# A change to a kernel

A Trainium2 kernel in raw Bass. Each change is traced through the code before it is run; then its result is given, and at the end why.

## The inputs

From the reference program:

~~~python
D_MODEL = 1024
BATCH = 1
SEQ = 256
DEPTH = 2
GRID_W = 64
CTX_LEN = 256
EPS = 1e-6
F_FLOOR = 1e-20
N_MOD = 6
HG_WIDTH = 512
HG_HEADS = 4
HG_DIM = HG_WIDTH // HG_HEADS
CHUNK = 16
SC_WIDTH = 512
SC_HALF = SC_WIDTH // 2
CONV_W = 3
IN_COLS = 5 * HG_WIDTH + 3 * SC_WIDTH
SPLITS = tuple(HG_WIDTH * i for i in range(1, 6)) + (5 * HG_WIDTH + SC_WIDTH, 5 * HG_WIDTH + 2 * SC_WIDTH)
PEER_HEADS = 8
PEER_QDIM = 256
PEER_HALF = PEER_QDIM // 2
N_KEYS = 128
N_EXPERTS = N_KEYS * N_KEYS
PEER_TOPK = 16
PEER_BLOCK = 128
N_MIXERS = 3
N_LAYERS_A = (DEPTH + 2) // N_MIXERS
N_LAYERS_B = (DEPTH + 1) // N_MIXERS
N_LAYERS_C = DEPTH // N_MIXERS
HEAD_DIM = 64
N_HEADS = D_MODEL // (2 * HEAD_DIM)
V_HEAD_DIM = 2 * HEAD_DIM
Q_BLOCK = 128
ROPE_THETA = 10000.0
D_FF = 4 * D_MODEL
HYENA_EMB_DIM = 33
HYENA_FILTER_ORDER = 64
HYENA_SHORT_WIDTH = 3
HYENA_DECAY_TARGET = 1e-2
HYENA_FAST_DECAY_PCT = 0.3
HYENA_SLOW_DECAY_PCT = 1.5
CONV_WIDTH = 31
NORM_EPS = 1e-6
LN_EPS = 1e-5
def setup_inputs(seed=0):
    out = dict(first_inputs(seed))
    for name, value in second_inputs(seed + 1).items():
        if name != "x":
            out[name + "_2"] = value
    return out
def setup_inputs(seed=0):
    import zlib
    import numpy as np
    out = dict(_drawn_inputs(seed))
    spreads = {}
    factors = {'ctx': 15.378,
     'c_ctx': 6.63,
     'norm_mlp_post_2': 2.872,
     'attn_lambda_2': 8.0,
     'attn_subln_2': 21.499,
     'hy_b_in_2': 4.31,
     'hy_b_short_2': 5.367,
     'hy_filt_freq_2': 3.697,
     'hy_b_out_2': 64.0,
     'norm_mix_pre_2': 2.779,
     'norm_mix_post_2': 2.839}
    for name, (base, spread) in spreads.items():
        noise = np.random.default_rng([zlib.crc32(name.encode()), seed]).standard_normal(out[name].shape)
        drawn = base * np.exp(spread * noise) if base else spread * noise
        out[name] = jnp.asarray(drawn.astype(out[name].dtype))
    for name, factor in factors.items():
        out[name] = (out[name] * factor).astype(out[name].dtype)
    return out
~~~

## The kernel

This version passes the check below. Parts that the changes do not touch are left out, as marked.

~~~python
from contextlib import ExitStack
import itertools
import numpy as np
import concourse.bass as bass
from concourse import mybir
from concourse.alu_op_type import AluOpType as ALU
ACT = mybir.ActivationFunctionType
AX = mybir.AxisListType.X
F32 = mybir.dt.float32
F32R = mybir.dt.float32r
U32 = mybir.dt.uint32
U8 = mybir.dt.uint8
P = 128
T = 256
NT = T // P
D = 1024
KT = D // P
CW = 512
# ... lines 19 to 30 left out
FF = 4096
EMB, ORDER = 33, 64
SLOTS = 6
# ... lines 34 to 37 left out
        self.eng, self.sem, self.n = eng, sem, 0
    def do(self, ins):
        self.n += 1
        ins.then_inc(self.sem, 1)
    def settle(self):
        self.eng.wait_ge(self.sem, self.n)
class Linear:
    def __init__(self, src, n, g0, e0, gens, split, m0, count):
        self.src, self.n, self.g0, self.e0, self.gens = src, n, g0, e0, gens
        self.split, self.m0 = split, m0
        self.count = count
def program(nc, A, out):
# ... lines 50 to 56 left out
    def sem(name):
        return ctx.enter_context(nc.semaphore(name))
    with ctx:
        ring = sb("ring", [P, 2, KT, CW])
        xs = sb("xs", [P, NT, D])
        cs = sb("cs", [P, NT, D])
        hA, hB = sb("hA", [P, NT, D]), sb("hB", [P, NT, D])
        hT = sb("hT", [P, KT, T])
        vec = sb("vec", [P, 3, D])
        GAIN, SCALE, SHIFT = range(3)
        GATE = SCALE
        pgate = sb("pgate", [P, D])
# ... lines 69 to 78 left out
        stat = sb("stat", [P, 16])
        eps = sb("eps", [P, 1])
        ARENA = 27776
        arena = sb("arena", [P, ARENA])
        W_HI = 2 * (FF // P) * T + NT * D
        hT_hi, hT_lo = rounded("hT_hi", [P, KT, T], "hT"), rounded("hT_lo", [P, KT, T], "hB")
        w_lo = rounded("w_lo", [P, 2, KT, CW], "ring")
        w_hi = rounded("w_hi", [P, 2, KT, CW], "arena", W_HI)
        hid_hi = rounded("hid_hi", [P, FF // P, T], "arena")
        hid_lo = rounded("hid_lo", [P, FF // P, T], "arena", FF // P * T)
        ps = ctx.enter_context(nc.psum_tensor("ps", [P, 8, 512], F32))
        spectra = nc.dram_tensor("spectra", [2, T, D], F32, kind="Internal").ap()
# ... lines 91 to 106 left out
        QUARTERS = 4
# ... lines 108 to 110 left out
        tr_low = sem("tr_low")
        sq_done = sem("sq_done")
        hid_high = sem("hid_high")
        ring_done = sem("ring_done")
        bank_free = sem("bank_free")
# ... lines 116 to 121 left out
        vec_full = sem("vec_full")
        vec_used = sem("vec_used")
        normed = sem("normed")
# ... lines 125 to 138 left out
        resid = sem("resid")
# ... lines 140 to 163 left out
        tab_in = sem("tab_in")
# ... lines 165 to 178 left out
        hid = sem("hid")
# ... lines 180 to 183 left out
        f_sin = sem("f_sin")
        f_h = sem("f_h")
        f_taps = sem("f_taps")
        filt_in = sem("filt_in")
        spec_out = sem("spec_out")
        f_pm = sem("f_pm")
        k_mm = sem("k_mm")
        k_out = sem("k_out")
        vv_ready = sem("vv_ready")
        y_freq = sem("y_freq")
# ... lines 194 to 199 stand in the diff
        plan = []
        place = [0, 0]
        counts = {False: [0, 0], True: [0, 0]}
        def linear(src, n, gens=None, split=False):
# ... lines 204 to 213 left out
        def chunked(w, c0=0):
            v = w.rearrange("(k p) n -> p k n", p=P)
# ... lines 216 to 222 stand in the diff
            L_mod[l] = linear(chunked(A["w_mod4"][l]), 12)
        def plan_in(m, l, order, split=False):
# ... lines 225 to 246 left out
        L_ao = linear(chunked(A["attn_w_out"]), 2)
        L_up, L_down = {}, {}
        L_up[0] = linear(chunked(A["w_mlp_in"][0]), 8, split=True)
        L_down[0] = linear(chunked_deep(A["w_mlp_out"][0]), 8, 2, split=True)
        L_hin = linear(chunked(A["hy_w_in"]), 6, split=True)
# ... lines 252 to 257 stand in the diff
            return [(GAIN, g), (SHIFT, mod(l, who, j)), (SCALE, mod(l, who, j + 1))]
        X, C = 0, 1
        rows = {}
        rows["n_c0"] = pre(0, C, A["norm1_g"][0], 0)
# ... lines 262 to 274 left out
        rows["n_m0"] = pre(2, X, A["norm_mlp_pre"][0], 3)
        rows["m_0"] = [(GAIN, A["norm_mlp_post"][0]), (GATE, mod(2, X, 5))]
        rows["n_h"] = pre(3, X, A["norm_mix_pre"][1], 0)
        rows["o_1"] = [(GAIN, A["norm_mix_post"][1]), (GATE, mod(3, X, 2)), (SHIFT, A["hy_b_out"])]
# ... lines 279 to 286 stand in the diff
                continue
            total += 16 * len(rs)
            rows_in[name] = total
        norm_order = [s for s in rows if s[0] in "np" and s != "final"]
        norm_buf = {s: hB if s in ("n_x0", "p_x0", "n_x1", "n_kv") else hA for s in norm_order}
        norm_no = {s: j for j, s in enumerate(norm_order)}
        turn_no = {s: j for j, s in enumerate(
            ["n_c0", "p_c0", "n_x0", "p_x0", "n_x1", "n_c1", "p_x1", "n_kv", "kc", "n_q", "q", "kx", "ao",
             "n_m0", "n_h", "vv", "n_m1"])}
        parts_of = {"n_c0": L_in[0], "n_c1": L_in[2], "n_q": L_qkv,
# ... lines 297 to 303 stand in the diff
                (2, 0, 0, NSEL), (2, 1, 0, NSEL)]
        PEER_GATE = [mod(0, C, 5), mod(0, X, 5), mod(0, C, 5), mod(1, X, 5)]
        GATE_OF = [0, 0, 1, 1, 2, 3, 3]
        SELS = [(w, t, n, j) for j, (w, t, lo, hi) in enumerate(SEGS) for n in range(lo, hi)]
        SEG_END = list(itertools.accumulate(hi - lo for _, _, lo, hi in SEGS))
# ... lines 309 to 323 left out
        for k, at in zip(PICK_ORDER[1:5], (7, 11, 15, 19)):
            PICK_SLOTS[k] = [at, at + 1, at + 2, at + 2, at + 3]
        for k, at in zip(PICK_ORDER[5:13], (70, 87, 98, 109, 120, 131, 142, 153)):
            PICK_SLOTS[k] = [at + i for i in range(5)]
        for k, at in zip(PICK_ORDER[13:16], (160, 165, 170)):
            PICK_SLOTS[k] = [at + i for i in range(5)]
        for k, at in zip(PICK_ORDER[17:], (7, 20, 33, 46, 58, 68, 78)):
# ... lines 331 to 342 left out
        TIMES = {1: Times(12, 16, 21), 3: Times(PAIRS[3], PAIRS[3] + 3, PAIRS[3] + 5)}
# ... lines 344 to 380 left out
        a.at = MAIN
# ... lines 382 to 406 left out
        assert a.at <= W_HI
        a.at = W_HI
# ... lines 409 to 419 stand in the diff
        Kf = a.take(2, NT, D)
        dft = mod_io[:, :, :].rearrange("p a b -> p (a b)").rearrange("p (c t f) -> p c t f", c=2, t=NT)
        assert a.at >= 2 * (FF // P) * T
        idft = a.take(2, NT, T)
        assert a.at <= W_HI
        a.at = W_HI
        Vf = a.take(2, NT, D)
        vNat = a.take(NT, D)
        a.at = W_HI + 2 * KT * CW
        hyb = a.take(24)
        hysw = a.take(24, 3)
        hysb = a.take(24)
# ... lines 432 to 438 stand in the diff
        f_spec = arena[:, a.at:a.at + 4 * D].rearrange("p (c d) -> p c d", c=2)
# ... lines 440 to 458 left out
        N_ATT_TABS = len(att_tabs)
# ... lines 460 to 472 left out
        N_HY_TABS = len(hy_tabs)
# ... lines 474 to 486 left out
        def wall_at(eng, n):
            eng.drain().then_inc(wall, 1)
            eng.wait_ge(wall, 4 * (n + 1))
        @block.sync
        def _(sp):
# ... lines 492 to 508 left out
            def load_rows(name):
                if name in ALT_ROWS:
                    if name == "p_c0":
                        sp.wait_ge(ring_done, L_in[0].g0 + L_in[0].n + 2)
                    else:
                        sp.wait_ge(peer_out, 5)
# ... lines 515 to 520 stand in the diff
                    sp.dma_start(vec[:, row, :], src.partition_broadcast(P)).then_inc(vec_full, 16)
            def modulation(l):
                L = L_mod[l]
                with sp.Fori(0, L.n // 2) as i:
                    for u in range(2):
                        chunk(L, i * 2 + u, i, u)
                        sp.wait_ge(mod_stored[u], i * 16 + 16 * (6 * l + 1))
# ... lines 528 to 584 left out
            load_rows("o_0")
            weights(L_ao)
# ... lines 587 to 594 stand in the diff
            load_rows("n_m1")
            weights(L_up[1])
            load_rows("m_1")
            weights(L_down[1])
        @block.tensor
        def _(pe):
            pe.sem_inc(ring_done, 2)
            def enter(L, u, i=0, e=None):
                g = L.g0 + u
                if L.split:
                    pe.wait_ge(low_done, i * (2 * QUARTERS) + QUARTERS * (L.m0 + u + 1))
                else:
                    pe.wait_ge(ring_full[g % 2], i * 16 + 16 * L.count[u])
                if e is not None:
                    pe.wait_ge(bank_free, i * 2 + (e + 1))
                return g % 2
# ... lines 611 to 623 left out
            def split_products(out_, stationary, moving, first, last):
                pe.matmul(out_, stationary[0], moving[0], start=first, stop=False)
                pe.matmul(out_, stationary[0], moving[1], start=False, stop=False)
                return pe.matmul(out_, stationary[1], moving[0], start=False, stop=last)
            def split_tokens_chunk(s, e, lhs, k0, first, last):
                for t in range(NT):
                    for k in range(KT):
                        ts = slice(t * P, (t + 1) * P)
                        mm = split_products(ps[:, 2 * (e % 2) + t, :], [x[:, k0 + k, ts] for x in lhs],
                                            [w[:, s, k, :] for w in (w_hi, w_lo)], first and k == 0, last and k == KT - 1)
                mm.then_inc(ring_done, 1)
# ... lines 635 to 641 left out
            def features(L, rhs, c0=0):
                if L.n - c0 >= 4 and (L.n - c0) % 2 == 0:
                    with pe.Fori(0, (L.n - c0) // 2) as i:
                        for u in range(2):
                            s = enter(L, c0 + u, i, L.e0 + c0 + u)
                            if L.split:
                                split_features_chunk(s, L.e0 + u)
                            else:
                                features_chunk(s, L.e0 + c0 + u, rhs)
                else:
                    for c in range(c0, L.n):
                        features_chunk(enter(L, c, 0, L.e0 + c), L.e0 + c, rhs)
            def tokens(L, lhs):
                if L.n >= 4:
                    with pe.Fori(0, L.n // 2) as i:
                        for u in range(2):
                            s = enter(L, u, i, L.e0 + u)
                            if L.split:
                                split_tokens_chunk(s, L.e0 + u, (hT_hi, hT_lo), 0, True, True)
                            else:
                                tokens_chunk(s, L.e0 + u, lhs)
                else:
                    for c in range(L.n):
                        tokens_chunk(enter(L, c, 0, L.e0 + c), L.e0 + c, lhs)
# ... lines 666 to 679 left out
            def turned(name):
                pe.wait_ge(tr_out, 4 * (turn_no[name] + 1))
                if name in parts_of:
                    pe.wait_ge(tr_low, 4 * (low_no[name] + 1))
            def turn_norm(name):
                turn(name, norm_buf[name], normed, lambda t: NT * norm_no[name] + t + 1)
                turned(name)
# ... lines 687 to 699 left out
            def turn_tile(name, src, t):
                r = turn_no[name]
                pe.wait_ge(normed, NT * norm_no[name] + t + 1)
                pe.wait_ge(tr_out, 4 * r)
                for half in range(2):
                    turn_quarter(src, r, 2 * t + half, 4 + 2 * t + half)
            def tile_turned(name, t):
                pe.wait_ge(tr_out, 4 * turn_no[name] + 2 * t + 2)
# ... lines 708 to 996 left out
            def scores(j):
# ... lines 998 to 1001 left out
                for half in range(2):
# ... lines 1003 to 1017 stand in the diff
                        pe.wait_ge(k_out, 2 * n + part)
# ... lines 1019 to 1120 left out
            turn("kx", kxN, heads_in, lambda t: NT + t + 1)
            pe.wait_ge(tr_out, 4 * (turn_no["kx"] + 1))
# ... lines 1123 to 1135 stand in the diff
                for half in range(2):
                    for j in range(4):
# ... lines 1138 to 1143 left out
            pe.wait_ge(tab_in, 16 * (N_ATT_TABS + N_HY_TABS))
            for b in range(KT):
                o = ps[:, 4 + b // 2, (b % 2) * T:(b % 2 + 1) * T]
                for part in range(2):
                    for ft in range(NT):
                        mm = pe.matmul(o, Yf[:, part, ft, b * P:(b + 1) * P], idft[:, part, ft, :],
# ... lines 1150 to 1159 stand in the diff
            roots = [0]
            def root(col):
                roots[0] += 1
                act.wait_ge(ms_ready, roots[0])
                act.activation(stat[:, col:col + NT], stat[:, col:col + NT], ACT.Sqrt, bias=eps[:, 0:1]).then_inc(root_ready, 1)
            def turn_norm(name):
                root(0)
                turn_parts(name)
            act.sem_inc(bank_free, 2)
# ... lines 1169 to 1174 left out
            def chunk_there(L, c):
                act.wait_ge(ring_done, L.g0 + c + 3)
            def copy_features(L, c, dst, func=ACT.Copy):
                chunk_there(L, c)
                act.activation(dst.rearrange("p b t -> p (b t)"), pair(L.e0 + c), func).then_inc(bank_free, 1)
            def copy_tokens(L, c, dst):
# ... lines 1181 to 1189 stand in the diff
            def turn(name, dst):
                r = turn_no[name]
                for q in range(4):
                    t, half = q // 2, q % 2
                    act.wait_ge(tr_done, 4 * r + q + 1)
                    act.activation(dst[:, 4 * half:4 * half + 4, t * P:(t + 1) * P],
                                   ps[:, 4 + q, :].rearrange("p (j t) -> p j t", j=4), ACT.Copy).then_inc(tr_out, 1)
# ... lines 1197 to 1206 left out
            def turn_copy(name, dst, q, bank):
                t, half = q // 2, q % 2
                act.wait_ge(tr_done, 4 * turn_no[name] + q + 1)
                act.activation(dst[:, 4 * half:4 * half + 4, t * P:(t + 1) * P],
                               ps[:, bank, :].rearrange("p (j t) -> p j t", j=4), ACT.Copy).then_inc(tr_out, 1)
# ... lines 1212 to 1239 left out
            def forget(L, c):
# ... lines 1241 to 1243 left out
                act.activation(k.rearrange("p h t -> p (h t)"), pair(L.e0 + c), ACT.Sigmoid,
                               scale=-1.0).then_inc(bank_free, 1)
# ... lines 1246 to 1275 left out
            def turn_tile(name, t):
                root_tile(t)
                for half in range(2):
                    turn_copy(name, hT, 2 * t + half, 4 + 2 * t + half)
# ... lines 1280 to 1379 left out
            def filter_pieces():
                for j in range(3):
# ... lines 1382 to 1385 left out
                    act.activation(f_x[0:ORDER, :], ps[0:ORDER, 0, 0:T], ACT.Identity, scale=f_b[0:ORDER, 3:4],
                                   bias=f_b[0:ORDER, 4 + j:5 + j]).then_inc(f_lin, 1)
# ... lines 1388 to 1397 left out
            def attention():
                for j in range(NT * AH):
# ... lines 1400 to 1403 left out
                    for half in range(2):
                        act.activation(prob[:, par, half, :], ps[:, b + half, :], ACT.Exp, scale=AD ** -0.5,
                                       bias=a_small[:, par, half:half + 1],
                                       accum_out=a_small[:, par, 2 + half:3 + half]).then_inc(s_exp, 1)
# ... lines 1408 to 1411 left out
                act.activation(ao_ms, ao_ms, ACT.Sqrt, scale=1.0 / P, bias=eps[:, 0:1]).then_inc(ao_root, 1)
            def attention_out(j):
# ... lines 1414 to 1417 left out
                act.activation(aT[:, par].rearrange("p a b -> p (a b)"), ps[:, par, :], ACT.Copy).then_inc(a_out, 1)
# ... lines 1419 to 1427 stand in the diff
                    sq = hid_sq[:, c % 2, :]
                    chunk_there(L, c)
                    if c >= 2:
                        act.wait_ge(hid, n - 1)
                    act.activation(sq, pair(L.e0 + c), ACT.Relu).then_inc(bank_free, 1)
                    act.wait_ge(bank_free, L.e0 + c + 3)
                    act.activation(sq, sq, ACT.Square).then_inc(sq_done, 1)
# ... lines 1435 to 1450 stand in the diff
                yield FIRST_PAIRS
                for half in range(2):
                    turn_copy("n_c1", hT_hi, half, 4 + half)
# ... lines 1454 to 1508 left out
            act.activation(stat[:, 8:10], stat[:, 8:10], ACT.Exp).then_inc(lam_exps, 1)
            turn("q", qT)
# ... lines 1511 to 1529 stand in the diff
                for b in range(4):
                    j = 4 * c + b
                    ins = act.activation(zT[:, j, :], ps[:, 2 * (e % 2) + b // 2, (b % 2) * T:(b % 2 + 1) * T],
                                         ACT.Identity, bias=hyb[:, j:j + 1])
                ins.then_inc(bank_free, 1)
                after(L_hin, c)
            r = turn_no["vv"]
            for q in range(4):
# ... lines 1538 to 1547 stand in the diff
            roots = [0]
            dve.wait_ge(first_in, 16 * N_FIRST)
# ... lines 1550 to 1568 left out
            def squares(src, col, junk):
                for t in range(NT):
                    ins = dve.tensor_tensor_reduce(junk[:, t, :], src[:, t, :], src[:, t, :], 1.0 / D, 0.0, ALU.mult,
# ... lines 1572 to 1578 left out
            def rms(src, col, junk):
                squares(src, col, junk)
                inverse(col)
# ... lines 1582 to 1589 left out
            def norm_rows(v):
                st.do(dve.scalar_tensor_tensor(v[:, SCALE, :], v[:, SCALE, :], 1.0, v[:, GAIN, :], ALU.add, ALU.mult))
                st.settle()
# ... lines 1593 to 1598 left out
            def rows_done(name):
                dve.wait_ge(normed, NT * (norm_no[name] + 1))
                dve.sem_inc(vec_used, 1)
            def gated_tile(name, L, dst, tmp, t, done):
                dve.wait_ge(vec_full, rows_in[name])
                for c in range(2):
                    e, cols = L.e0 + c, slice(c * CW, (c + 1) * CW)
# ... lines 1606 to 1609 left out
                    ins = dve.tensor_tensor(tmp[:, t, cols], ps[:, 2 * (e % 2) + t, :], vec[:, GATE, cols], ALU.mult)
# ... lines 1611 to 1623 left out
            def weigh_tile(n, t, bank):
                ts = slice(t * P, (t + 1) * P)
# ... lines 1626 to 1632 left out
            def peer_entry(name, gate, p, dst, done):
                L, v = L_out[{0: 0, 2: 3}[p]], alt_rows[name]
                dve.wait_ge(alt_full, rows_in[name])
# ... lines 1636 to 1639 left out
                run(pick((p, 0, 0)))
                gated_tile(gate, L, dst, hA, 1, done)
# ... lines 1642 to 1650 stand in the diff
                                      ALU.subtract).then_inc(low_done, 1)
            def turn_low(name, quarters=range(4)):
                for q in quarters:
                    to = (slice(None), slice(4 * (q % 2), 4 * (q % 2) + 4), slice(q // 2 * P, (q // 2 + 1) * P))
                    dve.wait_ge(tr_out, 4 * turn_no[name] + q + 1)
                    dve.tensor_tensor(hT_lo[to], ps[:, 4 + q, :].rearrange("p (j t) -> p j t", j=4), hT_hi[to].bitcast(F32),
                                      ALU.subtract).then_inc(tr_low, 1)
# ... lines 1658 to 1692 left out
            def norm(name, src):
                rms(src, 0, norm_buf[name])
                norm_scale(name, src)
                norm_shift(name)
                turn_parts(name)
# ... lines 1698 to 1705 left out
            def gated_chunk(name, L, c, tmp):
                dve.wait_ge(vec_full, rows_in[name])
                cols = slice(c * CW, (c + 1) * CW)
# ... lines 1709 to 1713 left out
            def residual(name, L, dst, tmp):
                dve.wait_ge(bank_free, L.e0 + 2 + 2)
                st.settle()
                for t in range(NT):
                    ins = dve.tensor_tensor(dst[:, t, :], dst[:, t, :], tmp[:, t, :], ALU.add)
                    if t < NT - 1:
                        st.do(ins)
                ins.then_inc(resid, 1)
                dve.wait_ge(resid, resid_no[name] + 1)
                dve.sem_inc(vec_used, 1)
            def gated(name, L, dst, tmp):
# ... lines 1725 to 1746 stand in the diff
                B = 1 << l
                def halves(b):
# ... lines 1749 to 1760 left out
                for d in range(2):
                    left, right = [v[:, :, 0] for v in halves((SF, SB)[d])]
                    ins = dve.tensor_tensor(left, left, right, ALU.mult)
# ... lines 1764 to 1785 left out
            def diagonal(count):
                dve.wait_ge(lev_mm, count)
                for t in range(NT):
                    ins = dve.tensor_tensor(att[:, t, :, t * P:(t + 1) * P],
# ... lines 1790 to 2180 left out
            for j in range(NT * AH):
# ... lines 2182 to 2192 left out
                dve.scalar_tensor_tensor(prob[:, par, 0, :], prob[:, par, 1, :], a_small[:, par, 3:4], prob[:, par, 0, :],
                                         ALU.mult, ALU.add).then_inc(a_ready, 1)
# ... lines 2195 to 2198 left out
            dve.wait_ge(ao_norm, NT * AH)
            for t in range(NT):
# ... lines 2201 to 2212 stand in the diff
                    dve.tensor_tensor(hid_lo[:, hs, :].rearrange("p b t -> p (b t)"), hid_sq[:, c % 2, :],
                                      hid_hi[:, hs, :].rearrange("p b t -> p (b t)").bitcast(F32), ALU.subtract).then_inc(hid, 1)
# ... lines 2215 to 2226 stand in the diff
                    st.do(dve.tensor_scalar(zc[:, j, :], zT[:, j, :], hysw[:, j, 1:2], hysb[:, j:j + 1], ALU.mult, ALU.add))
                st.settle()
                for tap in (0, 2):
                    to = slice(1, T) if tap == 0 else slice(0, T - 1)
                    fr = slice(0, T - 1) if tap == 0 else slice(1, T)
                    for j in range(4 * c, 4 * c + 4):
                        st.do(dve.scalar_tensor_tensor(zc[:, j, to], zT[:, j, fr], hysw[:, j, tap:tap + 1], zc[:, j, to],
                                                       ALU.mult, ALU.add))
                    st.settle()
                after(L_hin, c)
            x0, x1, vg = zc[:, 0:8, :], zc[:, 8:16, :], zc[:, 16:24, :]
            dve.tensor_tensor(vg, vg, x1, ALU.mult).then_inc(vv_ready, 1)
            dve.wait_ge(k_out, 4)
            dve.wait_ge(tab_in, 16 * (N_ATT_TABS + N_HY_TABS + 1))
            kr, ki, vr, vs = Kf[:, 0], Kf[:, 1], Vf[:, 0], Vf[:, 1]
            st.do(dve.tensor_tensor(Yf[:, 0], vr, kr, ALU.mult))
            st.do(dve.tensor_tensor(ytmp, vs, ki, ALU.mult))
            st.settle()
            st.do(dve.tensor_tensor(Yf[:, 0], Yf[:, 0], ytmp, ALU.add))
# ... lines 2246 to 2251 left out
            for b in range(KT):
                st.do(dve.scalar_tensor_tensor(vg[:, b, :], vg[:, b, :], hyd[:, b:b + 1],
# ... lines 2254 to 2274 stand in the diff
            for dst, src in first_consts:
                pool.dma_start(dst, src).then_inc(first_in, 16)
            for dst, src in consts:
                pool.dma_start(dst, src).then_inc(consts_in, 16)
            for j, (p, t, n, seg) in enumerate(SELS):
# ... lines 2280 to 2286 left out
                if j == 4:
                    pool.wait_ge(vec_used, stage_no["p_c0"] + 1)
                    pool.wait_ge(st_done, 1)
                if j == SEG_END[4] + (-SEG_END[4]) % SLOTS:
                    pool.wait_ge(vec_used, stage_no["p_x1"] + 1)
                pool.sem_inc(gathers_sent, 1)
                at = bass.IndirectOffsetOnAxis(ap=eidx[:, p % 2, t, n:n + 1], axis=0)
                pool.indirect_dma_start(uv[:, j % SLOTS, :], None, A["peer_uv"], at).then_inc(uv_full[j % SLOTS], 16)
# ... lines 2295 to 2310 stand in the diff
    c["eps"] = np.full((P, 1), EPS, f32)
# ... lines 2312 to 2365 left out
def kernel(**inputs):
# ... lines 2367 to 2371 left out
    for name, v in {**lay_out(given), **tables()}.items():
        v = np.ascontiguousarray(v)
        arrays["in_" + name] = v
        A[name] = nc.dram_tensor("in_" + name, v.shape, mybir.dt.from_np(v.dtype), kind="ExternalInput").ap()
# ... lines 2376 to 2379 left out
~~~

## The check

Each version is built for the chip and then run in the instruction-level simulator with its race detector on. The run must end, and the outputs must be finite and agree with the reference within bounds. A version can fail by a data race, a semaphore race, a deadlock, NaN or inf, wrong values, a read of memory that it has not written, or a refusal by the build. The simulator fills memory that was never written with NaN and refuses most reads of bytes that still belong to an earlier tile.

## Change 1, to the kernel above

~~~diff
--- before.py
+++ after.py
@@ -194,6 +194,13 @@
         conv_mm = sem("conv_mm")
         stored = sem("stored")
         wall = sem("wall")
+        y_mm = sem("y_mm")
+        y_sum = sem("y_sum")
+        y_root = sem("y_root")
+        x_ready = sem("x_ready")
+        x_root = sem("x_root")
+        post_full = sem("post_full")
+        post_used = sem("post_used")
         ms_ready = sem("ms_ready")
         root_ready = sem("root_ready")
         dve_step, act_step, pool_step = sem("dve_step"), sem("act_step"), sem("pool_step")
@@ -216,7 +223,7 @@
             return lambda c: v[:, :, bass.ds(c * CW + c0 * CW, CW)]
         def chunked_deep(w):
             v = w.rearrange("(g k p) n -> g p k n", k=KT, p=P)
-            return lambda c: v[c % 4, :, :, (c // 4) * CW:(c // 4 + 1) * CW]
+            return lambda c: v[c // 2, :, :, (c % 2) * CW:(c % 2 + 1) * CW]
         L_mod, L_in, L_out, L_wq = {}, {}, {}, {}
         IN_ORDER = [1, 2, 3, 0, 5, 7, 6, 4]
         def plan_mod(l):
@@ -252,6 +259,10 @@
         L_hout = linear(chunked(A["hy_w_out"]), 2)
         L_up[1] = linear(chunked(A["w_mlp_in"][1]), 8, split=True)
         L_down[1] = linear(chunked_deep(A["w_mlp_out"][1]), 8, 2, split=True)
+        STAGES = [(L_ao, "o_0", "n_m0", L_up[0]), (L_down[0], "m_0", "n_h", L_hin),
+                  (L_hout, "o_1", "n_m1", L_up[1]), (L_down[1], "m_1", None, None)]
+        def tile_banks(L, t):
+            return 2 * ((L.e0 + t) % 2)
         def mod(l, who, j):
             return mods[l, who, j * D:(j + 1) * D]
         def pre(l, who, g, j):
@@ -279,8 +290,10 @@
         rows["n_m1"] = pre(3, X, A["norm_mlp_pre"][1], 3)
         rows["m_1"] = [(GAIN, A["norm_mlp_post"][1]), (GATE, mod(3, X, 5))]
         ALT_ROWS = ["p_c0", "p_x1"]
+        POST_ROWS = ["o_0", "m_0", "o_1", "m_1"]
+        post_in = dict(zip(POST_ROWS, itertools.accumulate(16 * len(rows[name]) for name in POST_ROWS)))
         stage_no, rows_in, total = {}, {}, 0
-        for j, (name, rs) in enumerate(rows.items()):
+        for j, (name, rs) in enumerate((name, rs) for name, rs in rows.items() if name not in POST_ROWS):
             stage_no[name] = j
             if name in ALT_ROWS:
                 rows_in[name] = 16 * len(rs) * (ALT_ROWS.index(name) + 1)
@@ -297,7 +310,7 @@
                     "n_m0": L_up[0], "n_h": L_hin, "n_m1": L_up[1]}
         low_no = {s: j for j, s in enumerate(parts_of)}
         resid_no = {s: j for j, s in enumerate(
-            ["r_c0", "r_x0", "r_x1", "final", "o_0", "m_0", "o_1", "m_1"])}
+            ["r_c0", "r_x0", "r_x1", "final"])}
         PARTS = 4
         HQ, NQ = PH // PARTS, NSEL // PARTS
         SEGS = [(0, 0, 0, NSEL), (0, 1, 0, NQ), (1, 0, 0, NSEL), (1, 1, 0, NSEL), (0, 1, NQ, NSEL),
@@ -409,11 +422,9 @@
         prob = a.take(2, 2, 2 * T)
         aT = a.take(2, 4, P)
         oN = a.take(NT, D)
-        yA = oN
         a = Area()
         a.at = 2 * (FF // P) * T
         hid_sq = cs
-        yM = cs
         a = Area()
         zT = a.take(24, T)
         zc = a.take(24, T)
@@ -432,7 +443,16 @@
         hyd = a.take(KT)
         Yf = zT.rearrange("p a b -> p (a b)")[:, 0:2 * NT * D].rearrange("p (c t d) -> p c t d", c=2, t=NT)
         ytmp = zT.rearrange("p a b -> p (a b)")[:, 2 * NT * D:3 * NT * D].rearrange("p (t d) -> p t d", t=NT)
-        yH = Vf[:, 0]
+        yH = cs
+        assert a.at <= ARENA - D
+        post_row = {GAIN: pgate[:, :], GATE: arena[:, ARENA - D:], SHIFT: arena[:, W_HI - D:W_HI]}
+        def y_tile(k, t):
+            if k == 2:
+                return yH[:, t, :].rearrange("p (c f) -> p c f", c=2)
+            b = tile_banks(STAGES[k][0], t)
+            return ps[:, b:b + 2, :]
+        def y_junk(k, t):
+            return (Kf[:, 1] if k == 2 else cs)[:, t, :]
         a = Area()
         taps = a.take(NT, 2 * D)
         f_sum = a.take(NT, D)
@@ -515,6 +535,12 @@
                     for row, src in rows[name]:
                         sp.dma_start(alt_rows[name][:, row, :], src.partition_broadcast(P)).then_inc(alt_full, 16)
                     return
+                if name in POST_ROWS:
+                    if name != "o_0":
+                        sp.wait_ge(post_used, POST_ROWS.index(name))
+                    for row, src in rows[name]:
+                        sp.dma_start(post_row[row], src.partition_broadcast(P)).then_inc(post_full, 16)
+                    return
                 if stage_no[name]:
                     sp.wait_ge(vec_used, stage_no[name])
                 for row, src in rows[name]:
@@ -587,8 +613,8 @@
             load_rows("n_m0")
             weights(L_up[0])
             load_rows("m_0")
+            load_rows("n_h")
             weights(L_down[0])
-            load_rows("n_h")
             weights(L_hin)
             load_rows("o_1")
             weights(L_hout)
@@ -1003,15 +1029,62 @@
                     ds_ = slice(half * AD, (half + 1) * AD)
                     mm = pe.matmul(ps[:, b + half, :], qT[ds_, h, t * P:(t + 1) * P], kT[ds_, h, :], start=True, stop=True)
                 mm.then_inc(s_mm, 1)
-            def mlp(i):
-                turn_norm(f"n_m{i}")
-                features(L_up[i], hT)
+            def out_tokens(L):
+                for t in range(NT):
+                    for c in range(2):
+                        s = (L.g0 + c) % 2
+                        if t == 0:
+                            enter(L, c)
+                        if c == 0:
+                            pe.wait_ge(bank_free, L.e0 + t + 1)
+                        for k in range(KT):
+                            mm = pe.matmul(ps[:, tile_banks(L, t) + c, :], hT[:, k, t * P:(t + 1) * P], ring[:, s, k, :],
+                                           start=k == 0, stop=k == KT - 1)
+                        if t == NT - 1:
+                            mm.then_inc(ring_done, 1)
+                    if t == 0:
+                        mm.then_inc(y_mm, 1)
+            def down_part(L, c, t):
+                s, g = (L.g0 + c) % 2, c // 2
+                ts = slice(t * P, (t + 1) * P)
+                for k in range(KT):
+                    mm = split_products(ps[:, tile_banks(L, t) + c % 2, :], [x[:, KT * g + k, ts] for x in (hid_hi, hid_lo)],
+                                        [w[:, s, k, :] for w in (w_hi, w_lo)], g == 0 and k == 0, g == 3 and k == KT - 1)
+                return mm
+            def down(i):
                 L = L_down[i]
-                for c in range(8):
-                    e = L.e0 + c // 4
-                    s = enter(L, c, 0, e if c % 4 == 0 else None)
-                    pe.wait_ge(hid, 8 * i + min(2 * (c % 4) + 2, 8))
-                    split_tokens_chunk(s, e, (hid_hi, hid_lo), KT * (c % 4), c % 4 == 0, c % 4 == 3)
+                for c in range(6):
+                    enter(L, c)
+                    pe.wait_ge(hid, 8 * i + 2 * (c // 2) + 2)
+                    for t in range(NT):
+                        if c == 0:
+                            pe.wait_ge(bank_free, L.e0 + t + 1)
+                        mm = down_part(L, c, t)
+                    mm.then_inc(ring_done, 1)
+                enter(L, 6)
+                pe.wait_ge(hid, 8 * i + 8)
+                down_part(L, 6, 0)
+                enter(L, 7)
+                down_part(L, 7, 0).then_inc(y_mm, 1)
+                down_part(L, 6, 1).then_inc(ring_done, 1)
+                down_part(L, 7, 1).then_inc(ring_done, 1)
+            def split_features_tile(s, e, t):
+                ts = slice(t * P, (t + 1) * P)
+                for b in range(4):
+                    o = ps[:, 2 * (e % 2) + b // 2, (b % 2) * T + t * P:(b % 2) * T + (t + 1) * P]
+                    for k in range(KT):
+                        mm = split_products(o, [w[:, s, k, b * P:(b + 1) * P] for w in (w_hi, w_lo)],
+                                            [x[:, k, ts] for x in (hT_hi, hT_lo)], k == 0, k == KT - 1)
+                return mm
+            def tile_split(name, t):
+                tile_turned(name, t)
+                pe.wait_ge(tr_low, 4 * low_no[name] + 2 * t + 2)
+            def next_features(k):
+                L, _, name, N = STAGES[k]
+                turn_tile(name, hA, 0)
+                turn_tile(name, hA, 1)
+                turned(name)
+                features(N, hT, 0)
             def spectrum(basis, srcs, n):
                 for part in range(2):
                     if n or part:
@@ -1123,13 +1196,11 @@
             attention()
             turn("ao", oN, ao_norm, lambda t: NT * AH + t + 1)
             pe.wait_ge(tr_out, 4 * (turn_no["ao"] + 1))
-            tokens(L_ao, hT)
-            wall_at(pe, 1)
-            mlp(0)
-            wall_at(pe, 2)
+            out_tokens(L_ao)
+            next_features(0)
+            down(0)
             pe.wait_ge(tab_in, 16 * (N_ATT_TABS + N_HY_TABS))
-            turn_norm("n_h")
-            features(L_hin, hT)
+            next_features(1)
             r = turn_no["vv"]
             pe.wait_ge(vv_ready, 1)
             for t in range(NT):
@@ -1150,10 +1221,9 @@
                                        start=part == 0 and ft == 0, stop=part == 1 and ft == NT - 1)
             mm.then_inc(conv_mm, 1)
             pe.wait_ge(vv_ready, 2)
-            tokens(L_hout, hT)
-            wall_at(pe, 3)
-            mlp(1)
-            wall_at(pe, 4)
+            out_tokens(L_hout)
+            next_features(2)
+            down(1)
         @block.scalar
         def _(act):
             st = Steps(act, act_step)
@@ -1181,9 +1251,9 @@
                 chunk_there(L, c)
                 e = L.e0 + c
                 act.activation(dst, ps[:, 2 * (e % 2):2 * (e % 2) + 2, :], ACT.Copy).then_inc(bank_free, 1)
-            def split_high(L, c):
+            def split_high(L, c, quarters=range(QUARTERS)):
                 s = (L.g0 + c) % 2
-                for q in range(QUARTERS):
+                for q in quarters:
                     ks = slice(q * KT // QUARTERS, (q + 1) * KT // QUARTERS)
                     act.wait_ge(part_full[s][q], 16 * L.count[c])
                     act.activation(w_hi[:, s, ks, :], ring[:, s, ks, :], ACT.Copy).then_inc(high_done, 1)
@@ -1419,9 +1489,44 @@
                 act.wait_ge(ao_mm, j + 1)
                 act.activation(rope_tmp[:, par * P:(par + 1) * P], ps[:, 2 + par, 0:P], ACT.Square,
                                accum_out=ao_ms[:, j:j + 1]).then_inc(ao_sq, 1)
+            def y_root_tile(k, t):
+                L = STAGES[k][0]
+                if k == 2:
+                    act.wait_ge(y_sum, t + 1)
+                elif t == 0:
+                    act.wait_ge(y_mm, k + 1)
+                else:
+                    act.wait_ge(ring_done, L.g0 + L.n + 2)
+                st.do(act.activation(y_junk(k, t).rearrange("p (c f) -> p c f", c=2), y_tile(k, t), ACT.Square,
+                                     accum_out=stat[:, 2 + t:3 + t]))
+                st.settle()
+                act.activation(stat[:, 2 + t:3 + t], stat[:, 2 + t:3 + t], ACT.Sqrt, scale=1.0 / D,
+                               bias=eps[:, 0:1]).then_inc(y_root, 1)
+            def x_root_tile(k, t):
+                act.wait_ge(x_ready, NT * k + t + 1)
+                st.do(act.activation(y_junk(k, t), xs[:, t, :], ACT.Square, accum_out=stat[:, t:t + 1]))
+                st.settle()
+                act.activation(stat[:, t:t + 1], stat[:, t:t + 1], ACT.Sqrt, scale=1.0 / D,
+                               bias=eps[:, 0:1]).then_inc(x_root, 1)
+            def turn_tile_high(name, t):
+                for half in range(2):
+                    turn_copy(name, hT_hi, 2 * t + half, 4 + 2 * t + half)
+            def out_stage(k):
+                _, _, name, N = STAGES[k]
+                y_root_tile(k, 0)
+                if name is None:
+                    y_root_tile(k, 1)
+                    return
+                x_root_tile(k, 0)
+                split_high(N, 0, (0, 1, 2))
+                y_root_tile(k, 1)
+                turn_tile_high(name, 0)
+                split_high(N, 0, (3,))
+                x_root_tile(k, 1)
+                turn_tile_high(name, 1)
+                split_high(N, 1)
             def mlp(i):
                 stream = [(L, c) for L in (L_up[i], L_down[i]) for c in range(8)]
-                turn_norm(f"n_m{i}")
                 L = L_up[i]
                 for c in range(8):
                     n = 8 * i + c
@@ -1435,16 +1540,8 @@
                     act.wait_ge(sq_done, n + 1)
                     act.activation(hid_hi[:, 4 * c:4 * c + 4, :].rearrange("p b t -> p (b t)"), sq, ACT.Copy).then_inc(hid_high, 1)
                     split_high(*stream[c + 2])
-                L = L_down[i]
                 for c in range(2, 8):
-                    split_high(L, c)
-                    if c in (5, 7):
-                        b = 0 if c == 5 else 1
-                        act.wait_ge(ring_done, L.g0 + 4 * b + 3 + 3)
-                        e = L.e0 + b
-                        act.activation(yM[:, :, b * CW:(b + 1) * CW], ps[:, 2 * (e % 2):2 * (e % 2) + 2, :],
-                                       ACT.Copy).then_inc(bank_free, 1)
-                root(2)
+                    split_high(L_down[i], c)
             def context_tile():
                 yield FIRST_PAIRS - 3
                 root_tile(0)
@@ -1511,19 +1608,15 @@
             turn("kx", kT[:, :, T:2 * T])
             attention()
             turn("ao", hT)
-            for c in range(2):
-                copy_tokens(L_ao, c, yA[:, :, c * CW:(c + 1) * CW])
-            root(2)
-            wall_at(act, 1)
+            out_stage(0)
             mlp(0)
-            wall_at(act, 2)
+            out_stage(1)
             act.wait_ge(tab_in, 16 * (N_ATT_TABS + N_HY_TABS))
             def spectrum(dst, n):
                 for part in range(2):
                     act.wait_ge(k_mm, 2 * n + part + 1)
                     act.activation(dst[:, part].rearrange("p t (c d) -> p (t c) d", c=2), ps[:, 4:8, :],
                                    ACT.Copy).then_inc(k_out, 1)
-            turn_norm("n_h")
             for c in range(6):
                 chunk_there(L_hin, c)
                 e = L_hin.e0 + c
@@ -1538,10 +1631,9 @@
                 act.wait_ge(tr_done, 4 * r + q + 1)
                 act.activation(vNat[:, q // 2, (q % 2) * 512:(q % 2 + 1) * 512], ps[:, 4 + q, :], ACT.Copy).then_inc(tr_out, 1)
             spectrum(Vf, 1)
-            root(2)
-            wall_at(act, 3)
+            out_stage(2)
             mlp(1)
-            wall_at(act, 4)
+            out_stage(3)
         @block.vector
         def _(dve):
             st = Steps(dve, dve_step)
@@ -1642,9 +1734,9 @@
                 squares_tile(dst, 1, hA)
                 norm_tile(name, dst, 1, v)
                 rows_done(name)
-            def split_low(L, c):
+            def split_low(L, c, quarters=range(QUARTERS)):
                 s = (L.g0 + c) % 2
-                for q in range(QUARTERS):
+                for q in quarters:
                     ks = slice(q * KT // QUARTERS, (q + 1) * KT // QUARTERS)
                     dve.wait_ge(high_done, QUARTERS * (L.m0 + c) + q + 1)
                     dve.tensor_tensor(w_lo[:, s, ks, :], ring[:, s, ks, :], w_hi[:, s, ks, :].bitcast(F32),
@@ -1725,22 +1817,64 @@
                 for c in range(2):
                     gated_chunk(name, L, c, tmp)
                 residual(name, L, dst, tmp)
-            def post(name, y):
-                dve.wait_ge(vec_full, rows_in[name])
-                rms(y, 2, hA)
-                st.do(dve.tensor_tensor(vec[:, GAIN, :], vec[:, GAIN, :], vec[:, GATE, :], ALU.mult))
-                st.settle()
-                for t in range(NT):
-                    st.do(dve.scalar_tensor_tensor(hA[:, t, :], y[:, t, :], stat[:, 2 + t:3 + t], vec[:, GAIN, :],
-                                                   ALU.mult, ALU.mult))
-                st.settle()
-                for t in range(NT):
-                    ins = dve.tensor_tensor(xs[:, t, :], xs[:, t, :], hA[:, t, :], ALU.add)
-                    if t < NT - 1:
-                        st.do(ins)
-                ins.then_inc(resid, 1)
-                dve.wait_ge(resid, resid_no[name] + 1)
-                dve.sem_inc(vec_used, 1)
+            def halves_of(row):
+                return row.rearrange("p (c f) -> p c f", c=2)
+            def add_out_bias(t):
+                L = STAGES[2][0]
+                if t == 0:
+                    dve.wait_ge(y_mm, 3)
+                else:
+                    dve.wait_ge(ring_done, L.g0 + L.n + 2)
+                b = tile_banks(L, t)
+                dve.tensor_tensor(y_tile(2, t), ps[:, b:b + 2, :], halves_of(post_row[SHIFT]), ALU.add).then_inc(bank_free, 1)
+                dve.wait_ge(bank_free, L.e0 + t + 3)
+                dve.sem_inc(y_sum, 1)
+            def post_tile(k, t):
+                L = STAGES[k][0]
+                if k == 2:
+                    add_out_bias(t)
+                dve.wait_ge(y_root, NT * k + t + 1)
+                st.do(dve.reciprocal(stat[:, 2 + t:3 + t], stat[:, 2 + t:3 + t]))
+                st.settle()
+                ins = dve.scalar_tensor_tensor(halves_of(hA[:, t, :]), y_tile(k, t), stat[:, 2 + t:3 + t],
+                                               halves_of(post_row[GAIN]), ALU.mult, ALU.mult)
+                if k != 2:
+                    ins.then_inc(bank_free, 1)
+                    dve.wait_ge(bank_free, L.e0 + t + 3)
+                else:
+                    st.do(ins)
+                    st.settle()
+                dve.tensor_tensor(xs[:, t, :], xs[:, t, :], hA[:, t, :], ALU.add).then_inc(x_ready, 1)
+            def next_norm_tile(k, t):
+                name = STAGES[k][2]
+                dve.wait_ge(x_root, NT * k + t + 1)
+                st.do(dve.reciprocal(stat[:, t:t + 1], stat[:, t:t + 1]))
+                st.settle()
+                st.do(dve.scalar_tensor_tensor(hA[:, t, :], xs[:, t, :], stat[:, t:t + 1], vec[:, SCALE, :], ALU.mult, ALU.mult))
+                st.settle()
+                dve.tensor_tensor(hA[:, t, :], hA[:, t, :], vec[:, SHIFT, :], ALU.add).then_inc(normed, 1)
+            def out_stage(k):
+                _, own, name, N = STAGES[k]
+                dve.wait_ge(post_full, post_in[own])
+                st.do(dve.tensor_tensor(post_row[GAIN], post_row[GAIN], post_row[GATE], ALU.mult))
+                st.settle()
+                if name is not None:
+                    dve.wait_ge(vec_full, rows_in[name])
+                    norm_rows(vec)
+                post_tile(k, 0)
+                if name is None:
+                    post_tile(k, 1)
+                    return
+                next_norm_tile(k, 0)
+                split_low(N, 0, (0, 1, 2))
+                post_tile(k, 1)
+                dve.sem_inc(post_used, 1)
+                turn_low(name, (0, 1))
+                next_norm_tile(k, 1)
+                split_low(N, 0, (3,))
+                turn_low(name, (2, 3))
+                rows_done(name)
+                split_low(N, 1)
             def flat(b):
                 return b.rearrange("p h t -> p (h t)")
             def scan_update(l, queries, last):
@@ -2201,12 +2335,9 @@
                 o = oN[:, t, :].rearrange("p (h d) -> p h d", h=AH)
                 r = ao_ms.rearrange("p (h t) -> p t h", t=NT)[:, t, :].unsqueeze(2).to_broadcast([P, AH, P])
                 dve.tensor_tensor(o, o, r, ALU.mult).then_inc(ao_norm, 1)
-            dve.wait_ge(bank_free, L_ao.e0 + 2 + 2)
-            post("o_0", yA)
-            wall_at(dve, 1)
+            out_stage(0)
             def mlp(i):
                 stream = [(L, c) for L in (L_up[i], L_down[i]) for c in range(8)]
-                norm(f"n_m{i}", xs)
                 for c in range(8):
                     hs = slice(4 * c, 4 * c + 4)
                     dve.wait_ge(hid_high, 8 * i + c + 1)
@@ -2215,12 +2346,9 @@
                     split_low(*stream[c + 2])
                 for L, c in stream[10:]:
                     split_low(L, c)
-                dve.wait_ge(bank_free, L_down[i].e0 + 2 + 2)
-                post(f"m_{i}", yM)
             mlp(0)
-            wall_at(dve, 2)
+            out_stage(1)
             dve.wait_ge(tab_in, 16 * (N_ATT_TABS + N_HY_TABS))
-            norm("n_h", xs)
             for c in range(6):
                 dve.wait_ge(bank_free, L_hin.e0 + c + 3)
                 for j in range(4 * c, 4 * c + 4):
@@ -2254,21 +2382,9 @@
                                                ps[:, 4 + b // 2, (b % 2) * T:(b % 2 + 1) * T], ALU.mult, ALU.add))
             st.settle()
             dve.tensor_tensor(hT[:, :, :], vg, x0, ALU.mult).then_inc(vv_ready, 1)
-            dve.wait_ge(vec_full, rows_in["o_1"])
-            for c in range(2):
-                cols = slice(c * CW, (c + 1) * CW)
-                e = L_hout.e0 + c
-                dve.wait_ge(ring_done, L_hout.g0 + c + 3)
-                for t in range(NT):
-                    ins = dve.tensor_tensor(yH[:, t, cols], ps[:, 2 * (e % 2) + t, :], vec[:, SHIFT, cols], ALU.add)
-                    if t < NT - 1:
-                        st.do(ins)
-                ins.then_inc(bank_free, 1)
-            dve.wait_ge(bank_free, L_hout.e0 + 2 + 2)
-            post("o_1", yH)
-            wall_at(dve, 3)
+            out_stage(2)
             mlp(1)
-            wall_at(dve, 4)
+            out_stage(3)
         @block.gpsimd
         def _(pool):
             st = Steps(pool, pool_step)
@@ -2295,16 +2411,16 @@
             wall_at(pool, 0)
             for dst, src in att_tabs:
                 pool.dma_start(dst, src).then_inc(tab_in, 16)
-            wall_at(pool, 1)
+            pool.wait_ge(y_mm, 1)
             for dst, src in hy_tabs:
                 pool.dma_start(dst, src).then_inc(tab_in, 16)
-            wall_at(pool, 2)
             pool.wait_ge(spec_out, 32)
+            pool.wait_ge(ring_done, L_down[0].g0 + L_down[0].n + 2)
             pool.dma_start(Kf, spectra.rearrange("c (t p) d -> p c t d", p=P)).then_inc(tab_in, 16)
-            for n in (3, 4):
-                wall_at(pool, n)
-            pool.dma_start(out.rearrange("b (t p) d -> p (b t) d", p=P), xs[:, :, :]).then_inc(stored, 16)
-            pool.wait_ge(stored, 16)
+            for t in range(NT):
+                pool.wait_ge(x_ready, NT * 3 + t + 1)
+                pool.dma_start(out.rearrange("b (t p) d -> p (b t) d", p=P)[:, t, :], xs[:, t, :]).then_inc(stored, 16)
+            pool.wait_ge(stored, 32)
 def tables():
     f32 = np.float32
     c = {"ident": np.eye(P, dtype=f32), "mean_mat": np.full((P, P), 1.0 / P, f32)}
~~~

### Trace

1. Hunks in diff order.
- Seven semaphores are added: y_mm, y_sum, y_root, x_ready, x_root, post_full, post_used.
- chunked_deep goes from `c % 4, c // 4` to `c // 2, c % 2`.
- STAGES and tile_banks are added. POST_ROWS leave stage_no and rows_in, and post_in is added. resid_no loses four names.
- yA and yM go. yH becomes cs. post_row is pgate, arena[ARENA-D:] and arena[W_HI-D:W_HI].
- SP: load_rows gets a post branch, and n_h loads before the L_down[0] weights.
- PE: out_tokens, down and next_features replace tokens, mlp and turn_norm. Walls 1 to 4 go.
- ACT: y_root_tile, x_root_tile and out_stage. split_high takes quarters.
- DVE: post_tile, next_norm_tile and out_stage. split_low takes quarters.
- Pool: y_mm and ring_done waits replace walls, and the store goes per tile.

2. Arena sums, in fp32 elements. W_HI = 2·32·256 + 2·1024 = 18432. w_hi covers 18432 to 26624. hyb, hysw and hysb take 24+72+24, ending at 26744, and hyd ends at 26752. ARENA-D = 27776-1024 = 26752, so the assert holds exactly. zT and zc end at 12288, Kf at 16384 and idft at 17408. SHIFT is 17408..18432, directly after idft. The post rows meet neither w_hi, the tables nor hid.

3. Who still uses pgate and arena 26752.. when SP issues o_0? That load has no wait of its own. SP reaches it behind the earlier row and weight loads, whose ring waits follow PE into the attention projections. The peer gating and the rest of the attention layout are left out, so this stays a residual risk. For the later rows, m_0, o_1 and m_1 wait for post_used 1, 2 and 3. DVE raises it after post_tile(k,1), where the GAIN read has been covered by bank_free or settle, and GATE was settled earlier. These reloads are ordered.

4. Row counts. post_full: o_0's rows are omitted, but the sum comes from the same lists; o_1 has three and m_1 two. vec_used loses four increments (the old post) and stage_no loses the same four names. rows_done supplies one per n_m0, n_h and n_m1. n_h loads after n_m0's rows_done, which precedes L_up features, so moving it ahead of the L_down weights makes no cycle.

5. down. With c//2 as K group, c = 0,1 use hid blocks 0..7, which are hid chunks 0 and 1, and the wait is 8i+2. At c = 4 it is 8i+6, and at c = 6 it is 8i+8. Banks are tile_banks + c%2, so each bank holds one 512-column accumulation with start at g=0, k=0 and stop at g=3, k=7. The PSUM page says `first_mm` clears the whole bank, and here no two groups share one. The weight slice `v[c // 2, ..., (c % 2) * CW...]` matches. Chunk 6 is used for t=0, then 7 for t=0, then both for t=1, and ring_done is raised only after the t=1 use: 6+2 = 8 increments.

6. Stage PSUM release. bank_free starts at 2. Tile t writes when bank_free ≥ e0+t+1, the standard two-generation rule. DVE raises it once per tile and waits e0+t+3. The next linear has e0+2 and waits e0+3, tile 0 freed, with the same parity. ACT's Square and DVE's read of one tile's banks are ordered by y_root; PE meanwhile writes the other pair. Transposes use banks 4 to 7, ACT copies before DVE's turn_low through tr_out, and `turned` waits on tr_low. No collision follows.

7. y_mm: out_tokens raises it once on the last t=0 matmul, down once on chunk 7 t=0, giving 1,2,3,4, and ACT waits k+1, except at k=2, where DVE waits 3. The TensorE page states matmuls complete in program order, so that covers both halves. Tile 1 waits ring_done g0+n+2, reached after the last chunk.

8. Deadlock by hand, k=2. DVE: post_tile(0) adds bias and raises y_sum=1. ACT squares, y_root=5. DVE adds, x_ready=5. ACT x_root=5, then high quarters 0-2. DVE norms tile 0, low 0-2, add_out_bias(1), y_sum=2. ACT y_root=6, turn_tile_high(0) after PE's turn_tile(0), high quarter 3. DVE post_tile(1) gives x_ready=6, then turn_low 0,1. ACT x_root=6. DVE norms tile 1, low 3. ACT turns tile 1, DVE turn_low 2,3. ACT's chunk 0 needs its ring slot, released by PE's t=1 work, which waits on nothing in this stage. No cycle. At k=3 both engines run tiles 0 and 1 only; x_ready ends at 8, as Pool's waits 7 and 8 need.

9. Scratch. Could cs still be in use? At k=1 and 3 the last hid_sq reader raises hid, PE waits 8i+8, then y_mm. At k=2 DVE writes cs after waiting x_root of stage 1, beyond ACT's junk writes; mlp(1) writes it after features that need tile 1's norm. Kf[:,1] as junk at k=2 follows DVE's last ki read through y_sum, and hid_lo overwrites it only after x_root. stat columns are passed likewise, with settle between accumulator, Sqrt and reciprocal.

10. hT_hi shares hT. Tile 0's copy follows PE's transposes, which come after all out_tokens matmuls, so tr_done protects it. hA tile 0 is read by PE while DVE writes hA tile 1: disjoint. w_hi is written for k=0 only after y_mm 1, thus after the oN transposes, and part_full protects reused slots.

11. Pool. hy_tabs start after y_mm 1, when attention buffers are dead. Kf waits ring_done past down(0), so hid_lo's readers are finished. The wait for N_ATT+N_HY tables could see Kf's increments in principle, since Kf is not held behind the tables' completion; before the change Kf likewise followed wall 2 while engines waited for the same count. The tables now start a whole MLP earlier, so the real chance shrinks.

12. Math and operands. Sqrt(sum/D+eps), reciprocal, then y·r·(GAIN·GATE) equals the removed post; next_norm uses (1+SCALE)·GAIN and SHIFT. Each DVE instruction has one PSUM input, and shapes [P,2,512] agree. The four removed root(2) calls match the four removed rms calls of post, and the three removed turn_norm calls on ACT match the three removed norm calls on DVE, so ms_ready stays paired.

13. Nothing printed fails. The riskiest access is the unguarded o_0 load into pgate and the arena tail, whose earlier users are left out; later reloads are closed by `sp.wait_ge(post_used, POST_ROWS.index(name))`. The forecast is a pass, with a data race as the leading alternative.

Verdict before the run: it passes the check (chance of passing: 75 in 100).

### Result

The version failed with a semaphore race.

~~~text
SemaphoreRace: Pool (I-22469) increments semaphore 172:tab_in from 160 to 176 and is not ordered after PE (I-6771)'s wait for it >= 160, which can be met by Pool (I-22461) (incremented it to 80), Pool (I-22462) (incremented it to 96), Pool (I-22463) (incremented it to 112), Pool (I-22464) (incremented it to 128), Pool (I-22465) (incremented it to 144), Pool (I-22466) (incremented it to 160) and also by Pool (I-22462) (incremented it to 96), Pool (I-22463) (incremented it to 112), Pool (I-22464) (incremented it to 128), Pool (I-22465) (incremented it to 144), Pool (I-22466) (incremented it to 160) and this update: on hardware the wait may pass after either.
~~~

## Trying a fix

Step 11 of the trace already found this fault and dismissed it. `Pool (I-22461)` to `Pool (I-22466)` are the six table DMAs, ending at 160, and the increment to 176 is the `Kf` load. Tables may finish out of order, so `Kf` can stand in for `I-22461` in PE's wait for 160. A wait on Pool must order it.

~~~diff
--- before.py
+++ after.py
@@ -2417,4 +2417,5 @@
             pool.wait_ge(spec_out, 32)
             pool.wait_ge(ring_done, L_down[0].g0 + L_down[0].n + 2)
+            pool.wait_ge(tab_in, 16 * (N_ATT_TABS + N_HY_TABS))
             pool.dma_start(Kf, spectra.rearrange("c (t p) d -> p c t d", p=P)).then_inc(tab_in, 16)
             for t in range(NT):
~~~

Pool now issues the `Kf` load only after all ten tables have counted to 160. Its increment is then ordered after every increment that the waits for 160 on PE, ACT and DVE count, and DVE's wait for 176 is unchanged. The tables wait for nothing behind this line, so it adds no cycle. What remains is a hidden fault: the early `o_0` load into `pgate` and the arena tail, or early table loads over buffers whose layout is left out. Chance of passing: 80 in 100.

The patched version passed the check.

The pass confirms that Pool's wait for all tables ends the race with `Kf`; the patched version was not run on a chip. It cures the fault and keeps the change. It gives up the overlap of the `Kf` load with tables still in flight. "A wait on Pool must order it" is too strong: a semaphore of its own for `Kf`, which DVE then waits for, would also serve. The risks around `pgate` and the arena tail did not show.

## Why change 1 failed

The rule is that an increment which a wait did not count is safe when it is ordered after the wait, or after the increments that the wait counted. Here it was ordered after neither. The wait could therefore pass with one table still missing.

Before the change, wall 2 stood on Pool between the table loads and `Kf`, but every engine passed that wall ahead of its own wait for the tables. What kept that version free of the same race is likely the `eng.drain()` with which `wall_at` begins, on Pool between the table loads and `Kf`.

The Trainium skill's page "DMA: Bandwidth & Descriptors" states that two DMAs in flight sharing one semaphore can satisfy a wait before the first has fully landed, so a chip is exposed; likely rare here, because the tables are sent a whole MLP before `Kf`. Not run.

The trace in hindsight. Step 11 went wrong. It saw the hazard, "could see Kf's increments in principle, since Kf is not held behind the tables' completion", then closed it with "the real chance shrinks" and with the old code's wall. A semaphore race is decided by order, not by likelihood. Its reason, "The tables now start a whole MLP earlier", is also false as a comparison with the old code: there the tables were sent after wall 1, already ahead of `mlp(0)`, and the wait on `y_mm` moves them forward only within the output stage before it. The printed Pool lines of the failing version show no `tab_in` wait between the `hy_tabs` loads and `Kf`, and `down(0)`, which raises the awaited `ring_done`, stands before PE's wait for the tables. In the printed lines, nothing later on PE is needed for Pool to go on; the lines that raise `spec_out`, for which Pool also waits, are left out. That was enough to suspect the race beforehand, and the message confirms that no such order exists.

Step 13, "Nothing printed fails", therefore does not follow, and its leading alternative, a data race on the `o_0` rows, is not what was reported; the patched version keeps that load unchanged and passes. Step 9's order for `Kf[:, 1]` stands: DVE's `ki` read follows its wait for the tables and `Kf` together, which is sound because it counts every increment.

To carry over. When barriers are removed from around DMAs that share one counting semaphore, check, for every wait for a smaller count, that each increment which the wait does not count is ordered after the wait or after the increments that it counts; a small chance of overlap does not close the question.
